# A change to a kernel

A Trainium2 kernel in raw Bass. Each change is traced through the code before it is run; then its result is given, and at the end why.

## The inputs

From the reference program:

~~~python
D_MODEL = 1024
BATCH = 1
SEQ = 1024
DEPTH = 1
DEC_BATCH = 8
DEC_SEQ = 4
PAST_LEN = 4096
PAGE_SIZE = 128
MIX_ATTN = D_MODEL // 2
N_HEADS = 8
HEAD_DIM = MIX_ATTN // N_HEADS
N_KV_HEADS = 2
GROUP = N_HEADS // N_KV_HEADS
CONV_CH = D_MODEL - MIX_ATTN
CONV_W = 31
CMP_BLOCK = 32
CMP_STRIDE = 16
CMP_HID = 2 * HEAD_DIM
SLC_BLOCK = 64
TOP_K = 16
WINDOW = 512
Q_BLOCK = 128
D_FF = 4 * D_MODEL
PLE_DIM = 256
Q_COLS = N_HEADS * HEAD_DIM
KV_COLS = 2 * N_KV_HEADS * HEAD_DIM
GATE_COLS = 3 * N_HEADS
CONV_COLS = 2 * CONV_CH
N_IN = Q_COLS + 3 * KV_COLS + GATE_COLS + CONV_COLS
EPS = 1e-6
NEG = -1e30
FORCE_BONUS = 1e4
kernel_name = "nsa_conformer_parallel_heads_step"
F32 = jnp.float32
~~~

The reference program's inputs, by name, type and shape:

~~~text
x_prompt: float32 [1, 1024, 1024]
x_sample: float32 [8, 4, 1024]
p_prompt: float32 [1, 1, 1024, 256]
p_sample: float32 [1, 8, 4, 256]
cache_cmp_kv: float32 [1, 320, 128, 2, 2, 64]
cache_slc_kv: float32 [1, 320, 128, 2, 2, 64]
cache_win_kv: float32 [1, 8, 512, 2, 2, 64]
state_conv: float32 [1, 8, 30, 512]
page_table: int32 [8, 32]
g_attn: float32 [1, 1024]
w_in: float32 [1, 1024, 2328]
w_cmp1: float32 [1, 2, 32, 64, 128]
w_cmp2: float32 [1, 2, 128, 64]
pe_cmp: float32 [1, 2, 32, 64]
conv_w: float32 [1, 31, 512]
conv_b: float32 [1, 512]
ln_conv_g: float32 [1, 512]
ln_conv_b: float32 [1, 512]
w_out: float32 [1, 1024, 1024]
g_mlp: float32 [1, 1024]
w_up: float32 [1, 1024, 4096]
w_down: float32 [1, 4096, 1024]
g_ple: float32 [1, 1024]
w_ple: float32 [1, 256, 1024]
w_ple_gate: float32 [1, 1024, 1024]
g_final: float32 [1024]
~~~

## The kernel

This version passes the check below. Parts that the changes do not touch are left out, as marked.

~~~python
from contextlib import ExitStack
import concourse.bass as bass
from concourse import mybir
ALU = mybir.AluOpType
ACT = mybir.ActivationFunctionType
AX_X = mybir.AxisListType.X
F32 = mybir.dt.float32
F32R = mybir.dt.float32r
I32 = mybir.dt.int32
ds = bass.ds
P = 128
D = 1024
KT = D // P
T = 1024
QB = T // P
B, NEW = 8, 4
SR = B * NEW
R = T + SR
# ... lines 19 to 21 left out
NPG = PAST // PAGE
N_POOL = 320
H, KVH, G, DH = 8, 2, 4, 64
PAIRS = H // KVH
KVC = 2 * KVH * DH
C, CW = 512, 31
CT = C // P
# ... lines 29 to 43 left out
def after(eng, sem, n):
    if isinstance(n, int) and n <= 0:
        return
    eng.wait_ge(sem, n)
# ... lines 48 to 52 left out
class Chip:
# ... lines 54 to 57 left out
    def at(self, name, shape, dtype, offset):
        return self.nc.alloc_sbuf_tensor_at(name, shape, dtype, offset=self.base + offset)
    def sem(self, name):
        s = self.nc.alloc_semaphore(name=name)
        self.sems.append(s)
        return s
# ... lines 64 to 67 left out
    def store(self, eng, out, in_):
        eng.dma_start(out, in_).then_inc(self.stored, 16)
# ... lines 70 to 72 left out
RSTD_OFF = 33 * K1
KCS_OFF = RSTD_OFF + 4352
VCS_OFF = KCS_OFF + 8 * K1
SMALL_OFF = VCS_OFF + 8 * K1
AREA = 58 * K1
def build_program(nc, a):
    with ExitStack() as ctx:
        c = Chip(nc, ctx)
        c.a = a
        small = [SMALL_OFF]
# ... lines 83 to 104 left out
        c.QB = keep("QB", [P, B, 32])
# ... lines 106 to 114 left out
class Weights:
    def __init__(self, c, name, off, raw_slots=1, nk=KT, split_off=None):
        self.c, self.nk, self.raw_slots = c, nk, raw_slots
        self.raw = [c.at(f"{name}_raw{s}", [P, nk, P], F32, off + 512 * nk * s) for s in range(raw_slots)]
# ... lines 119 to 126 left out
        self.free = c.sem(f"{name}_psum_free")
    def load(self, sp, t, s, parts):
        rs = s % self.raw_slots
        after(sp, self.lo_ready, t - self.raw_slots + 1)
        for index, src in parts:
            sp.dma_start(self.raw[rs][index], src).then_inc(self.loaded[rs], 16)
    def split_hi(self, act, t, s, n_parts, nk=None):
# ... lines 134 to 138 left out
        self.c.nc.scalar.activation(self.hi[s][:, 0:nk, :], self.raw[rs][:, 0:nk, :], ACT.Copy).then_inc(self.hi_ready, 1)
    def split_lo(self, pool, t, s, nk=None):
        nk = nk or self.nk
        after(pool, self.hi_ready, t + 1)
        self.c.nc.gpsimd.tensor_tensor(self.lo[s][:, 0:nk, :], self.raw[s % self.raw_slots][:, 0:nk, :],
                                       self.hi[s][:, 0:nk, :].bitcast(F32), ALU.subtract).then_inc(self.lo_ready, 1)
# ... lines 145 to 168 left out
VW, VS, VC, KC, KS, KW = range(4, 10)
TILES = [("b", 0), ("a", 0), ("kv", KC), ("b", 1), ("a", 1), ("kv", VC), ("b", 2), ("a", 2), ("kv", VS), ("b", 3), ("a", 3), ("kv", VW),
# ... lines 171 to 173 left out
NR = QB + 1
# ... lines 175 to 179 left out
NQD = NPG // 8
# ... lines 181 to 196 left out
def n_rows(r):
    return P if r < QB else SR
# ... lines 199 to 202 left out
def front(c):
# ... lines 204 to 206 left out
    c.V = c.at("V", [P, QB, 2, P], F32, B1_OFF)
    rowbuf = [c.at(f"rowbuf{s}", [P, 3 * KVC], F32, B1_OFF + 8192 + 3072 * s) for s in range(2)]
    c.Vn = c.at("Vn", [P, 2, P], F32, B1_OFF + 14336)
# ... lines 210 to 216 left out
    crow = c.at("crow", [SR, 2, C], F32, RSTD_OFF)
    gT = c.at("gT", [P, R], F32, RSTD_OFF)
    rs = c.at("ln_rs", [P, R], F32, RSTD_OFF)
    lsq = c.at("ln_sq", [P, CT, CH], F32, B1_OFF + 8192)
    x_rows = [c.at(f"x_rows{r}", [P, D], F32, PROJ_OFF + 4096 * r) for r in range(NR)]
    c.proj = c.at("proj", [P, 10, R], F32, PROJ_OFF)
    u = c.at("u", [P, CT, HIST + R], F32, U_OFF)
    us = c.at("us", [P, CT, B, HIST + NEW], F32, US_OFF)
    Ahi = c.at("Ahi", [P, KT, R], F32R, A_OFF)
    Alo = c.at("Alo", [P, KT, R], F32R, A_OFF + 33792)
    t_conv = c.at("t_conv", [CW, C], F32, W1_OFF)
# ... lines 228 to 233 left out
    s_prod = [c.at(f"sampled_prod{s}", [P, CT, B, NEW], F32, REST_OFF + 512 * s) for s in range(2)]
    peT = c.at("peT", [P, 32], F32, REST_OFF + 1024)
    ss = c.at("x_sums", [P, NR], F32, REST_OFF + 1152)
    x_rstd = c.at("x_rstd", [P, NR], F32, REST_OFF + 1216)
    warm = c.at("warm", [P, 1], F32, REST_OFF + 1280)
# ... lines 239 to 244 stand in the diff
    raw = [c.at(f"raw{s}", [P, 4, 8 * DH], F32, raw_at[s]) for s in range(4)]
    relaid = [c.at(f"relaid{s}", [P, 4, 8 * DH], F32, relaid_at[s]) for s in range(4)]
    NC = 16 * NPG // 2
    Xhi = [c.at(f"Xhi{s}", [P, 8, NC + 2], F32R, A_OFF + 8256 * s) for s in range(2)]
    Xlo = [c.at(f"Xlo{s}", [P, 8, NC + 2], F32R, A_OFF + 8256 * (2 + s)) for s in range(2)]
    hid = c.at("hid", [P, 2, NC], F32, WRAW_OFF)
    c.q = c.at("q_back", [P, PAIRS, R], F32, U_OFF)
# ... lines 252 to 254 left out
    q_dram = nc.dram_tensor("q_spill", [P, PAIRS * R], F32, kind="Internal").ap()
# ... lines 256 to 261 left out
    g_loaded, g_spread, g_kept, x_loaded = c.sem("g_loaded"), c.sem("g_spread"), c.sem("g_rows_kept"), [c.sem(f"x_rows_loaded{r}") for r in range(NR)]
# ... lines 263 to 265 left out
    read = [c.sem("bank_a_read"), c.sem("bank_b_read")]
    x_hi = c.sem("x_hi_ready")
    x_sent = [c.sem(f"x_sent{s}") for s in range(4)]
# ... lines 269 to 275 stand in the diff
    w1_late, w1_loaded, w1_hi, w1_lo, w2_loaded = c.sem("w1_late_loaded"), [c.sem("w1_loaded0"), c.sem("w1_loaded1")], c.sem("w1_hi"), c.sem("w1_lo"), c.sem("w2_loaded")
    raw_loaded = [[c.sem(f"raw_loaded_{queue}{s}") for s in range(4)] for queue in ("sp", "pool")]
    padded, pe_hi, pe_lo, bias_kept = c.sem("x_padded"), c.sem("pe_hi"), c.sem("pe_lo"), c.sem("bias_kept")
# ... lines 279 to 284 left out
    conv_taps = CT * CW
    cs_pages = a["cache_cmp_kv"].rearrange("o n (q e) c h d -> (o n) q (e c h d)", e=2)
    cp_pages = a["prompt_cmp"].rearrange("o b (n q e) c h d -> (o b n) q (e c h d)", e=2, q=DH)
    with (nc.psum_tensor("ps_p0", [P, NCH, 512], F32) as ps0, nc.psum_tensor("ps_p1", [P, NCH, 512], F32) as ps1,
          nc.psum_tensor("ps_a", [P, 512], F32) as ps_a, nc.psum_tensor("ps_b", [P, 512], F32) as ps_b, nc.Block() as block):
        ps = (ps0, ps1)
        small = (ps_a, ps_b)
        ps_x, ps_h, ps_o = (ps1[:, 0, :], ps1[:, 1, :]), (ps1[:, 2, :], ps0[:, 0, :]), (ps0[:, 1, :], ps0[:, 2, :])
        def u_ready(eng, r):
            t = TILES.index(("a", r))
            eng.wait_ge(free[t % 2], t // 2 + 1)
        def both_read(eng, name):
            for half in range(2):
                eng.wait_ge(read[half], aux(name) + 1)
        def load_quad(eng, engine_type, part, g):
            s = g % 4
            if g == 0:
                eng.wait_ge(rows_sent[0], sent_from(0, QB - 2))
                eng.wait_ge(rows_sent[1], sent_from(1, QB - 1))
            elif g == 1:
# ... lines 305 to 311 stand in the diff
            if g == 0:
                pages = [cp_pages[n:n + 1] for n in range(4 * part, 4 * part + 4)]
            else:
                b, q = (g - 1) // NQD, (g - 1) % NQD
                _, at = nc.values_load_multi_w_load_instructions(
                    c.pages[0:1, ds(b * NPG + (8 * q + 4 * part), 4)], engines=[engine_type], min_val=0, max_val=N_POOL - 1)
# ... lines 318 to 324 stand in the diff
                src = a["x_prompt"][0, P * r:P * r + P, :] if r < QB else a["x_sample"].rearrange("b t f -> (b t) f")
                sp.dma_start(x_rows[r][0:n_rows(r), :], src).then_inc(x_loaded[r], 16)
            def weights(t):
                kind, n = TILES[t]
                if kind == "q":
                    parts = [((slice(0, P), slice(0, KT), slice(DH * e, DH * e + DH)), w_in[:, :, DH * n + e * G * DH:DH * n + e * G * DH + DH]) for e in range(2)]
# ... lines 331 to 334 left out
            def store_rows(r):
                both_read(sp, f"rows{r}")
                for e, (name_p, name_s) in enumerate(kv_out):
                    src = rowbuf[r % 2][:, KVC * e:KVC * e + KVC]
                    if r < QB:
# ... lines 340 to 342 left out
                    elif e < 2:
                        sp.dma_start(a[name_s][0].rearrange("b t c h d -> (b t) (c h d)"), src[0:SR, :]).then_inc(rows_sent[r % 2], 16)
                    else:
                        for b in range(B):
                            sp.dma_start(a[name_s][0, b, WIN - NEW:WIN].rearrange("t c h d -> t (c h d)"),
                                         src[NEW * b:NEW * b + NEW, :]).then_inc(rows_sent[r % 2], 16)
            for r in X_BATCHES[0]:
                rows(r)
            weights(0)
            for r in X_BATCHES[1]:
                rows(r)
            weights(1)
            for r in X_BATCHES[2]:
                rows(r)
            for t in range(2, 16):
                weights(t)
# ... lines 359 to 391 stand in the diff
            sp.wait_ge(crow_sent, 32)
            sp.wait_ge(g_moved, 96)
            sp.wait_ge(c.q_back, 16)
        @block.gpsimd
        def _(pool):
# ... lines 397 to 406 left out
            nc.gpsimd.iota(t_i[0:DH, 12:16], pattern=[[1, PAIRS]], base=127 + 1 - 3, channel_multiplier=0).then_inc(made, 1)
            pool.wait_ge(made, 8)
            nc.gpsimd.iota(t_i[DH:P, 12:16], pattern=[[1, PAIRS]], base=127 + 5 - 3, channel_multiplier=0).then_inc(made, 1)
            pool.wait_ge(made, 9)
            nc.gpsimd.memset(u[:, :, 0:HIST], 0.0).then_inc(u_zero, 1)
            nc.gpsimd.memset(c.QB[:], 0.0).then_inc(zeroed, 1)
            pool.wait_ge(scaled, NR)
            nc.gpsimd.memset(c.Vn[:], 0.0).then_inc(zeroed, 1)
            nc.gpsimd.memset(c.VcP[:], 0.0).then_inc(zeroed, 1)
            pool.wait_ge(zeroed, 3)
            shape = [P, CT, B, NEW]
            y_s = c.y[:, :, T:R].rearrange("p k (b t) -> p k b t", t=NEW)
            def new_u(r):
                u_ready(pool, r)
                nc.gpsimd.tensor_copy(us[:, r, :, HIST:HIST + NEW], u[:, r, HIST + T:HIST + R].rearrange("p (b t) -> p b t", t=NEW)).then_inc(s_new, 1)
            def tap(k):
                if k == 0:
                    pool.wait_ge(s_new, CT)
                    both_read(pool, "state")
                    pool.wait_ge(masked, 10)
                else:
                    pool.wait_ge(s_added, k)
                w = c.conv_w[:, :, k:k + 1].rearrange("p k (o t) -> p k o t", o=1).to_broadcast(shape)
                nc.gpsimd.tensor_tensor(s_prod[k % 2][:], us[:, :, :, k:k + NEW], w, ALU.mult).then_inc(s_made, 1)
# ... lines 431 to 452 stand in the diff
                nc.gpsimd.memset(Xlo[s][:, :, 128:NC + 2].bitcast(F32), 0.0).then_inc(padded, 1)
            for g in range(4, 1 + NQD * B):
                load_quad(pool, mybir.EngineType.Pool, 1, g)
        @block.scalar
        def _(act):
# ... lines 458 to 461 left out
            for n, name in enumerate(("conv_b", "ln_conv_g", "ln_conv_b")):
                act.dma_start(t_rows[32 + n * CT:32 + (n + 1) * CT, :], a[name].rearrange("o (k p) -> (o k) p", p=P)).then_inc(loaded, 16)
# ... lines 464 to 470 left out
            def square(r):
                n = n_rows(r)
# ... lines 473 to 480 left out
            def high(r):
                n = n_rows(r)
                for half in range(2):
                    act.wait_ge(turned[half], aux(f"xn{r}") + 1)
                    nc.scalar.activation(Ahi[:, 4 * half:4 * half + 4, P * r:P * r + n], small[half][:, 0:4 * n].rearrange("p (k n) -> p k n", n=n),
                                         ACT.Copy).then_inc(x_hi, 1)
            def keep_x(r):
                n, m = n_rows(r), X_KEPT_ORDER.index(r)
                for half in range(2):
# ... lines 490 to 492 left out
                    else:
                        act.wait_ge(turned[half], aux(f"xT{r}") + 1)
                        src = small[half]
# ... lines 496 to 498 left out
                    i = nc.scalar.activation(x_out[slot][:, :, 0:n], src[:, 0:4 * n].rearrange("p (k n) -> p k n", n=n), ACT.Copy)
                    i.then_inc(x0_kept if m < 2 else read[half], 1)
                if m < 2:
                    act.wait_ge(x0_kept, 2 * m + 2)
                else:
                    both_read(act, f"xT{r}")
# ... lines 505 to 507 left out
            def keep_state():
                for s in range(2):
                    act.wait_ge(turned[s], aux("state") + 1)
                    nc.scalar.activation(us[:, :, 4 * s:4 * s + 4, 0:HIST], small[s][:, 0:480].rearrange("p (k b t) -> p k b t", k=CT, b=4),
                                         ACT.Copy).then_inc(read[s], 1)
            def keep_conv():
                for e in range(2):
                    act.wait_ge(turned[e], aux("conv") + 1)
                    nc.scalar.activation(crow[:, e, :], small[e][0:SR, :], ACT.Copy).then_inc(read[e], 1)
# ... lines 517 to 527 stand in the diff
                src = ps[t % 2][:, :, 0:CH]
                if kind == "b":
                    nc.scalar.activation(three(u[:, n, HIST:HIST + R]), src, ACT.Sigmoid).then_inc(free[t % 2], 1)
                elif kind == "kv":
                    nc.scalar.activation(three(c.proj[:, n, :]), src, ACT.Copy).then_inc(free[t % 2], 1)
# ... lines 533 to 539 stand in the diff
                    act.wait_ge(ln_scaled, NCH)
                    t = 2 * SILU_UNITS.index(n) + k // 2
                    nc.scalar.activation(c.y[:, t, :], c.y[:, t, :], ACT.Silu, bias=c.conv_v[:, 2, t:t + 1],
                                         scale=c.conv_v[:, 1, t:t + 1]).then_inc(ln_done, 1)
            def hi(n):
                for k, g in enumerate(quads_of(n)):
# ... lines 546 to 551 left out
                    nc.scalar.activation(Xhi[n % 2][:, :, 64 * k:64 * k + 64], ps_x[v % 2].rearrange("p (n j) -> p j n", j=8), ACT.Copy).then_inc(hi_ready, 1)
                    silu(n, k)
            def pe_high(cc):
                act.wait_ge(padded, 2 * cc + 1)
                act.wait_ge(masked, 11)
                nc.scalar.activation(Xhi[cc][:, :, 128:130].rearrange("p j x -> p x j"), peT[:, 16 * cc:16 * cc + 16].rearrange("p (x j) -> p x j", j=8),
                                     ACT.Copy).then_inc(pe_hi, 1)
# ... lines 559 to 561 left out
            for half in range(2):
                nc.scalar.activation(g_rows[:, 512 * half:512 * half + 512], small[half][:], ACT.Copy).then_inc(g_kept, 1)
# ... lines 564 to 581 left out
            for t in range(2, NT):
# ... lines 583 to 593 left out
                if t == 8:
                    both_read(act, "state")
                    for s in range(4):
                        act.wait_ge(x_sent[s], 16 * (5 if s < 2 else 4))
                    act.dma_start(w1raw[0][:], a["w_cmp1"][0, 0].rearrange("(j e) d n -> (e d) j n", e=2)).then_inc(w1_loaded[0], 16)
                if t == 10:
# ... lines 600 to 605 stand in the diff
                        nc.scalar.activation(c.KnT[:, e, :], c.proj[:, KS + e, T:R], ACT.Copy)
                if t == 18:
                    act.wait_ge(zeroed, 1)
                    act.wait_ge(free[1], 9)
                    act.wait_ge(free[0], 9)
                    for e in range(KVH):
                        for g in range(G):
                            h = G * e + g
                            i = nc.scalar.activation(c.QB[DH * e:DH * e + DH, :, NEW * h:NEW * h + NEW],
# ... lines 615 to 624 stand in the diff
                    epilogue(t)
            pe_high(1)
            def gelu(n):
                b = UNITS[n][0]
# ... lines 629 to 633 left out
                if b is None:
                    nc.scalar.activation(c.pe_bias[:, cc:cc + 1], ps_h[n % 2][:, 128:129], ACT.Copy).then_inc(bias_kept, 1)
# ... lines 636 to 646 left out
            for n in range(NU):
                if n:
                    hi(n)
                if n == 1:
                    act.wait_ge(w1_late, 16)
                    nc.scalar.activation(w1hi[1][:, 8:16, :], w1raw[1][:, 8:16, :], ACT.Copy).then_inc(w1_hi, 1)
# ... lines 653 to 657 left out
        def _(pe):
# ... lines 659 to 669 left out
            def begin(half, name):
                pe.wait_ge(read[half], aux(name))
            def side(name):
# ... lines 673 to 699 left out
                else:
                    n = n_rows(r)
                    pe.wait_ge(free[1], 7)
                    pe.wait_ge(free[0], 7)
# ... lines 704 to 715 left out
            def turn(n, part):
                quads = quads_of(n)
                half = len(quads) // 2
                for k in range(half * part, half * part + half):
# ... lines 720 to 724 left out
                    elif v == 0:
                        pe.wait_ge(free[1], 9)
# ... lines 727 to 731 left out
            for half in range(2):
                nc.tensor.matmul(small[half][:], c.ones[0:1, :], g_row[:, 512 * half:512 * half + 512], start=True, stop=True).then_inc(g_spread, 1)
# ... lines 734 to 761 left out
            for t in range(2, NT):
                pe.wait_ge(W.lo_ready, t + 1)
                pe.wait_ge(free[t % 2], t // 2)
# ... lines 765 to 776 left out
            def layer1(n, part):
                cc = head_of(n, 0) // 2
                w = NC
                if part == 0 and n == 0:
                    pe.wait_ge(hi_ready, 2)
                    pe.wait_ge(pe_hi, 1)
                    pe.wait_ge(w1_lo, 1)
                elif part == 0:
# ... lines 785 to 787 left out
                    if n == 1:
                        pe.wait_ge(pe_lo, 2)
                        pe.wait_ge(w1_lo, 2)
                        pe.wait_ge(free[0], 10)
                elif n == 1:
                    pe.wait_ge(w1_lo, 3)
                kinds = ((w1hi, Xhi), (w1hi, Xlo), (w1lo, Xhi))
                js = range(8 * part, 8 * part + 8)
# ... lines 796 to 809 left out
            def layer2(n):
# ... lines 811 to 814 left out
                elif n == 0:
                    pe.wait_ge(w2_loaded, 32)
                    pe.wait_ge(free[0], 10)
# ... lines 818 to 831 left out
            def norm(n):
# ... lines 833 to 838 left out
                elif 1 <= j <= NCH and step == 0:
                    pe.wait_ge(ln_added, 2 * j)
                    if j == 1:
                        pe.wait_ge(read[1], aux("rows8") + 1)
# ... lines 843 to 845 left out
            for n in range(NU):
# ... lines 847 to 853 left out
                if n == 1:
                    pe.wait_ge(free[0], 10)
# ... lines 856 to 866 left out
        def _(dve):
# ... lines 868 to 879 left out
            def constants():
# ... lines 881 to 883 left out
                V_.tensor_copy(c.conv_w[:], ps1[:, 2, 64:64 + CT * 32].rearrange("p (k w) -> p k w", w=32)[:, :, 0:CW]).then_inc(masked, 1)
                V_.tensor_copy(peT[:], ps1[:, 2, 192:224]).then_inc(masked, 1)
            def variance(r):
                x = x_rstd[0:n_rows(r), r:r + 1]
                dve.wait_ge(squared, r + 1)
                V_.tensor_scalar(x, ss[0:n_rows(r), r:r + 1], 1.0 / D, EPS, ALU.mult, ALU.add).then_inc(x_var, 1)
# ... lines 890 to 900 left out
            def low(r):
                n = n_rows(r)
                for half in range(2):
                    dve.wait_ge(x_hi, 2 * r + half + 1)
                    x = (slice(0, P), slice(4 * half, 4 * half + 4), slice(P * r, P * r + n))
                    V_.tensor_tensor(Alo[x], small[half][:, 0:4 * n].rearrange("p (k n) -> p k n", n=n), Ahi[x].bitcast(F32),
                                     ALU.subtract).then_inc(read[half], 1)
# ... lines 908 to 910 left out
            def tap():
                ks = [k for k in range(CT) if ready[0] > k and done[k] < CW]
                if not ks:
                    return
                k = min(ks, key=lambda k: (-1 if last[k] is None else last[k], k))
                n = done[k]
                y, x, w = c.y[:, k, 0:T], u[:, k, n:n + T], c.conv_w[:, k, n:n + 1]
                if n == 0:
                    if k == 0:
                        dve.wait_ge(u_zero, 1)
                    u_ready(dve, k)
                    dve.wait_ge(masked, 10)
                    i = V_.tensor_scalar(y, x, w, c.conv_v[:, 0, k:k + 1], ALU.mult, ALU.add)
                else:
                    dve.wait_ge(conv_step, last[k] + 1)
                    i = V_.scalar_tensor_tensor(out=y, in0=x, scalar=w, in1=y, op0=ALU.mult, op1=ALU.add)
                i.then_inc(conv_step, 1)
                last[k] = steps[0]
                steps[0] += 1
                done[k] += 1
            ready = [0]
            def gated(t):
                n = TILES[t][1]
                dve.wait_ge(free[(t - 1) % 2], (t - 1) // 2 + 1)
                dve.wait_ge(W.done, t + 1)
                x = three(u[:, n, HIST:HIST + R])
                V_.tensor_tensor(x, ps[t % 2][:, :, 0:CH], x, ALU.mult).then_inc(free[t % 2], 1)
                ready[0] = n + 1
            def weights_low(t):
                dve.wait_ge(W.hi_ready, t + 1)
                V_.tensor_tensor(W.lo[t % 2][:], W.raw[0][:], W.hi[t % 2][:].bitcast(F32), ALU.subtract).then_inc(W.lo_ready, 1)
# ... lines 942 to 954 left out
            for t in range(1, NT):
                if t > 1:
                    tap()
                if t + 1 < NT:
                    weights_low(t + 1)
                for m in range(0 if t == 1 else 6 if TILES[t][0] == "a" else 7):
                    tap()
                if TILES[t][0] == "a":
                    gated(t)
                if t == 12:
                    dve.wait_ge(w1_hi, 1)
                    V_.tensor_tensor(w1lo[0][:], w1raw[0][:], w1hi[0][:].bitcast(F32), ALU.subtract).then_inc(w1_lo, 1)
            while steps[0] < conv_taps:
                tap()
            def lo(n, k):
                v = turns_before(n) + k
                dve.wait_ge(hi_ready, v + 1)
                x = (slice(0, P), slice(0, 8), slice(64 * k, 64 * k + 64))
                V_.tensor_tensor(Xlo[n % 2][x], ps_x[v % 2].rearrange("p (n j) -> p j n", j=8), Xhi[n % 2][x].bitcast(F32), ALU.subtract).then_inc(lo_ready, 1)
# ... lines 974 to 984 stand in the diff
                elif g > 4:
                    dve.wait_ge(pages_turned, 4 + NQD * 4 * ((g - 5) // NQD) + 3 * NQD + (g - 5) % NQD + 1)
                for i in range(4):
                    x = V_.tensor_copy(relaid[s][:, i, :].rearrange("p (m e d) -> p m e d", e=2, d=DH),
                                       raw[s][:, i, :].rearrange("p (e m d) -> p m e d", e=2, d=DH))
                x.then_inc(relaid_ready, 1)
            def keep(n):
                b, ch = UNITS[n]
                dve.wait_ge(l2_done, n + 1)
                head = slice(DH * (ch % 2), DH * (ch % 2) + DH)
# ... lines 995 to 1001 left out
                else:
                    V_.tensor_copy(c.VcS[:, :, b, head], ps_o[n % 2][:, 0:2 * DH].rearrange("p (f d) -> p f d", d=DH)).then_inc(l2_kept, 1)
            def norm(n):
                j, step = divmod(n - FIRST_NORM, 3)
                if 0 <= j < NCH:
# ... lines 1007 to 1011 left out
                    if step == 0:
                        if j:
                            dve.wait_ge(ln_var, j)
                        else:
                            dve.wait_ge(s_added, CW)
# ... lines 1017 to 1023 stand in the diff
                        V_.scalar_tensor_tensor(out=c.y[:, :, part], in0=ps_a[:, 0:CH].rearrange("p (o n) -> p o n", o=1).to_broadcast([P, CT, CH]),
                                                scalar=-1.0 / C, in1=c.y[:, :, part], op0=ALU.mult, op1=ALU.add).then_inc(ln_centred, 1)
                    else:
# ... lines 1027 to 1031 left out
            def norm_scale(n, k):
                if n not in SCALE_UNITS or k % 2 == 0:
                    return
                j = SCALE_UNITS.index(n)
# ... lines 1036 to 1039 left out
                else:
                    dve.wait_ge(ln_stat, NCH + 2 + j)
                    V_.tensor_tensor(c.y[:, :, part], c.y[:, :, part], rs[:, part].rearrange("p (o n) -> p o n", o=1).to_broadcast([P, CT, CH]),
                                     ALU.mult).then_inc(ln_scaled, 1)
# ... lines 1044 to 1053 stand in the diff
                dve.wait_ge(padded, 2 * cc + 2)
                dve.wait_ge(pe_hi, cc + 1)
                x = (slice(0, P), slice(0, 8), slice(128, 130))
                V_.tensor_tensor(Xlo[cc][x].rearrange("p j x -> p x j"), peT[:, 16 * cc:16 * cc + 16].rearrange("p (x j) -> p x j", j=8),
                                 Xhi[cc][x].rearrange("p j x -> p x j").bitcast(F32), ALU.subtract).then_inc(pe_lo, 1)
            relay(2)
            for n in range(NU):
                b, ch = UNITS[n]
                for k, g in enumerate(quads_of(n)):
# ... lines 1063 to 1066 left out
                    elif ch == 3 and b + 1 < B and k % 2 == 1:
                        relay(g + NQD - 1)
                        relay(g + NQD)
                    norm_scale(n, k)
                if n == 1:
                    value_weights_low(1)
                if n == 2:
                    dve.wait_ge(turned[0], aux("gate") + 1)
                    dve.wait_ge(g_moved, 48)
                    V_.tensor_copy(c.gate_p[:].rearrange("p q g -> p (q g)"), ps_a[:, 0:24 * QB]).then_inc(gate_kept, 1)
# ... lines 1077 to 1081 left out
class NextNorm:
    def __init__(self, c, name, gain, x_ready, sq, before=0):
        self.c, self.gain, self.sq = c, gain, sq
        self.x_ready, self.before = x_ready, before
# ... lines 1086 to 1099 left out
    def dve(self, dve, j, s):
        c, nc = self.c, self.c.nc
        after(dve, self.hi, j + 1)
        nc.vector.scalar_tensor_tensor(out=c.Alo2[:, ds(j, 1), :].rearrange("p o r -> p (o r)"), in0=c.xT[:, ds(j, 1), :].rearrange("p o r -> p (o r)"),
                                       scalar=c.gains[:, self.gain, ds(j, 1)],
                                       in1=c.Ahi2[:, ds(j, 1), :].rearrange("p o r -> p (o r)").bitcast(F32), op0=ALU.mult, op1=ALU.subtract).then_inc(self.lo, 1)
# ... lines 1106 to 1165 left out
GRP, ROWS = 4, 32
# ... lines 1167 to 1178 left out
RAW_PLACE = (AREA + 8192, RAW_OFF, HIY_OFF, HIY_OFF + 8192, AREA)
def attend(c, ps):
    nc, a = c.nc, c.a
    S = [c.at(f"S{i}", [P, KVH, width_of(i)], F32, S_OFF + 2 * S_PLACE[i]) for i in range(QB)]
# ... lines 1183 to 1190 left out
    raw = [c.at(f"s_raw{s}", [P, 8, 256], F32, RAW_PLACE[s]) for s in range(5)]
# ... lines 1192 to 1239 left out
        at = branch_columns(i)
# ... lines 1241 to 1258 left out
    def quad_at(st, after_start):
        return next((z for z in range(NZ) if START[z] + after_start == st), None)
# ... lines 1261 to 1267 left out
    for st in range(NS):
# ... lines 1269 to 1317 left out
    raw_loaded = [c.sem(f"s_raw_loaded{s}") for s in range(5)]
# ... lines 1319 to 1324 left out
    def page(h, bb, j):
        return raw[h % 5][:, 4 * (bb % 2) + j, :]
    def on_sp(sp):
        for h in range(2 * NZ):
# ... lines 1329 to 1331 left out
            for bb in (2 * (h % 2), 2 * (h % 2) + 1):
                b = GRP * group_of(z) + bb
                if place(z) == 0:
                    sp.dma_start(raw[h % 5][:, 4 * (bb % 2):4 * (bb % 2) + 4, :], win[b]).then_inc(raw_loaded[h % 5], 16)
                else:
                    _, pages = nc.values_load_multi_w_load_instructions(
                        c.pages[0:1, ds(b * NPG + 4 * (place(z) - 1), 4)], engines=[mybir.EngineType.SP], min_val=0, max_val=N_POOL - 1)
                    for j in range(4):
                        sp.dma_start(page(h, bb, j), cache[ds(pages[j], 1)].rearrange("o t f -> (o t) f")).then_inc(raw_loaded[h % 5], 16)
    def on_pool(pool):
# ... lines 1342 to 1354 left out
        nc.gpsimd.iota(t_seq[:], pattern=[[1, B], [0, NEW]], base=0, channel_multiplier=0, **f).then_inc(iotas, 1)
        nc.gpsimd.iota(t_tok[:], pattern=[[0, B], [1, NEW]], base=0, channel_multiplier=0, **f).then_inc(iotas, 1)
# ... lines 1357 to 1392 left out
    def on_pe(pe):
# ... lines 1394 to 1406 left out
        def qk(n, ch):
# ... lines 1408 to 1410 left out
            for br, k0, w in CHUNKS[n][ch]:
                for e in range(KVH):
                    rows = slice(DH * e, DH * e + DH)
# ... lines 1414 to 1427 left out
        def pv(k):
# ... lines 1429 to 1432 left out
            for j, (br, kb, _) in enumerate(BLOCKS[n][b0:b0 + 2]):
                for e in range(KVH):
                    rows = slice(DH * e, DH * e + DH)
# ... lines 1436 to 1440 left out
        def first_scores(gr):
            s = score_banks(("f", gr))
            for bb in range(GRP):
                b = GRP * gr + bb
                rows = slice(ROWS * bb, ROWS * bb + ROWS)
# ... lines 1446 to 1453 left out
        def turn_keys(z, half):
            h = 2 * z + half
            pe.wait_ge(raw_loaded[h % 5], arrived(h))
# ... lines 1457 to 1481 left out
        def quad_values(z):
# ... lines 1483 to 1489 left out
            for j in range(4):
                for bb in range(GRP):
                    rows = slice(ROWS * bb, ROWS * bb + ROWS)
                    mm = nc.tensor.matmul(ps[rows, 0:P], PTq[:, j, rows], page(2 * z + bb // 2, bb, j)[:, P:2 * P],
                                          start=(j == 0), stop=(j == 3 and not more))
            for j, v in enumerate(more):
                for bb in range(GRP):
                    rows = slice(ROWS * bb, ROWS * bb + ROWS)
# ... lines 1498 to 1541 left out
    def on_act(act):
# ... lines 1543 to 1557 left out
        def keep(k):
            w = 2 * P * len(BLOCKS[groups[k][0]][groups[k][1]:groups[k][1] + 2])
            nc.scalar.activation(PTs[k % 4][:, 0:w], bank(("p", k))[:, 0:w], ACT.Copy).then_inc(kept[0], 1)
        def keep_keys(z, bb):
            nc.scalar.activation(KT_[bb][:], bank(("k", z, bb)), ACT.Copy).then_inc(kept[0], 1)
        def keep_weights(z):
            nc.scalar.activation(PTq[:].rearrange("p j r -> p (j r)"), bank(("q", z)), ACT.Copy).then_inc(kept[0], 1)
            if place(z) < 2:
                w = P * (3 if place(z) == 0 else 1)
                nc.scalar.activation(PTn[:].rearrange("p j r -> p (j r)")[:, 0:w], bank(("n", z))[:, 0:w], ACT.Copy).then_inc(kept[0], 1)
        def keep_o(n):
            g, i = UNITS[n]
            act.wait_ge(pv_done, n + 1)
            nc.scalar.activation(c.mixA[:, g, P * i:P * i + P], ps_O[:, 0:P], ACT.Copy).then_inc(o_kept, 1)
        def quad_exps(z):
            act.wait_ge(max_ready, z + 1)
            slope = c.row_slope[:, 0:1]
            shift = nm[:, z % 2:z % 2 + 1]
            if place(z) < 2:
                e = 1 - place(z)
                x = Snew[:, e, 0:SR]
                nc.scalar.activation(x, x, ACT.Exp, bias=shift, scale=slope, accum_out=part_sum[:, z % 2, 1:2]).then_inc(sx_done, 1)
            else:
                nc.scalar.activation(alpha[:, z % 2:z % 2 + 1], mx[:, place(z) - 1:place(z)], ACT.Exp, bias=shift, scale=slope).then_inc(sx_done, 1)
            nc.scalar.activation(Ss[z % 2][:], Ss[z % 2][:], ACT.Exp, bias=shift, scale=slope, accum_out=part_sum[:, z % 2, 0:1]).then_inc(sx_done, 1)
# ... lines 1583 to 1586 left out
        for n in range(NU):
            for j, share in enumerate(with_step(n)):
# ... lines 1589 to 1591 left out
                        keep(k)
                z = quad_at(st, 1)
                if z is not None:
                    keep_keys(z, 2)
# ... lines 1596 to 1609 stand in the diff
                    nc.scalar.activation(Pc[:], Pc[:], ACT.Exp, bias=nm[:, 2:3], scale=c.row_slope[:, 0:1], accum_out=csum[:, 0:1]).then_inc(cmp_exp, 1)
                z = quad_at(st, 0)
                if z is not None:
                    keep_keys(z, 0)
                k = y_high_at(st)
                if k is not None:
                    if k == 0:
                        act.wait_ge(t_done, turn_no["o", NZ - 2] + 1)
                    nc.scalar.activation(c.y_hi[:, k, :], c.y[:, k, :], ACT.Copy).then_inc(c.mix_hi, 1)
# ... lines 1619 to 1622 left out
        for g in range(PAIRS):
            if g == PAIRS - 1:
                keep_o(NU - 1)
                act.wait_ge(o_kept, NU)
            nc.scalar.activation(c.mix_hi_part[:, g, :], c.mixA[:, g, :], ACT.Copy).then_inc(c.mix_hi, 1)
    def on_dve(dve):
        V_ = nc.vector
# ... lines 1630 to 1693 left out
        def first_scores(gr):
            s = 2 * (score_no["f", gr] % 2)
            dve.wait_ge(qk_done, score_no["f", gr] + 1)
            V_.tensor_tensor_reduce(Snew[:, 0, 0:SR], ps_S[:, s, 256:256 + SR], Dn[:, gr, :], 1.0, -3e38, ALU.add, ALU.max, mx[:, 0:1]).then_inc(score_read, 1)
            V_.tensor_tensor_reduce(Snew[:, 1, 0:SR], ps_S[:, s, 256 + SR:256 + 2 * SR], Dn[:, gr, :], 1.0, -3e38, ALU.add, ALU.max, mx[:, 9:10]).then_inc(score_read, 1)
# ... lines 1699 to 1767 left out
        for n in range(NU):
            for j, share in enumerate(with_step(n)):
# ... lines 1770 to 1807 left out
                if k is not None:
                    dve.wait_ge(c.mix_hi, k + 1)
                    V_.tensor_tensor(c.y_lo[:, k, :], c.y[:, k, :], c.y_hi[:, k, :].bitcast(F32), ALU.subtract).then_inc(c.mix_lo, 1)
        for g in range(PAIRS):
            dve.wait_ge(c.mix_hi, CT + g + 1)
            V_.tensor_tensor(c.mix_lo_part[:, g, :], c.mixA[:, g, :], c.mix_hi_part[:, g, :].bitcast(F32), ALU.subtract).then_inc(c.mix_lo, 1)
# ... lines 1814 to 1821 left out
HID_OFF = AREA
# ... lines 1823 to 1858 left out
def out_projection(c, ps):
# ... lines 1860 to 1872 left out
    zeroed = c.sem("zeroed")
# ... lines 1874 to 1936 left out
    W, before = c.W_mlp, c.W_out
# ... lines 1938 to 1970 left out
    half = (slice(0, P), slice(0, 4))
# ... lines 1972 to 2092 left out
def embedding(c, ps):
# ... lines 2094 to 2101 left out
    rows = [c.at(f"y_rows{s}", [P, D], F32, HID_OFF + (0, 4096, 42240, 46336)[s]) for s in range(4)]
    rs = c.at("y_rs", [P, NR], F32, HID_OFF + 31232)
    W, before, ssq, sq = c.W_ple, c.W_mlp, c.rstd, c.sq
# ... lines 2105 to 2115 left out
        part = USES[n][0]
# ... lines 2117 to 2288 left out
        V_ = nc.vector
# ... lines 2290 to 2361 left out
~~~

## The check

Each version is built for the chip and then run in the instruction-level simulator with its race detector on. The run must end, and the outputs must be finite and agree with the reference within bounds. A version can fail by a data race, a semaphore race, a deadlock, NaN or inf, wrong values, a read of memory that it has not written, or a refusal by the build. The simulator fills memory that was never written with NaN and refuses most reads of bytes that still belong to an earlier tile. The race detector takes semaphore waits and drains, with what follows from them, as order. Queue order serves between TensorE's matmuls and transposes, except in the row-tile case below; on another engine it does not order a compute instruction's write after an earlier compute instruction's read, whatever the distance. It also counts as data races, when nothing orders them, two engines on one PSUM bank and 32-partition quadrant, reads included; two matmuls from different row tiles of one tiling mode into one bank and quadrant; and two Pool instructions in which different Q7 cores both read or both write the same 16 partitions, the cores being counted from each operand's start partition. A wait on an engine's compute instruction covers its earlier compute instructions. Most reads of SBUF or PSUM bytes last written under another tensor's name are refused, padding included.

## Change 1, to the kernel above

~~~diff
--- before.py
+++ after.py
@@ -239,6 +239,7 @@
     g_row = c.at("g_row", [1, D], F32, W1_OFF + 7296 + 4096)
     w1hi = [c.at("w1hi0", [P, 16, P], F32R, W1_OFF), c.at("w1hi1", [P, 16, P], F32R, A_OFF + 33792 + 16 * K1)]
     w1lo = [c.at("w1lo0", [P, 16, P], F32R, W1_OFF + 8 * K1), c.at("w1lo1", [P, 16, P], F32R, A_OFF + 33792 + 24 * K1)]
+    w1early = c.at("w1_early", [P, 8, P], F32, RSTD_OFF)
     w1raw = [c.at("w1raw0", [P, 16, P], F32, W1_OFF + 8 * K1), c.at("w1raw1", [P, 16, P], F32, A_OFF + 33792 + 24 * K1)]
     raw_at = (proj_at(VW), proj_at(VW) + 8 * K1, U_OFF, U_OFF + 8 * K1)
     relaid_at = (A_OFF + 33792, A_OFF + 33792 + 8 * K1, PROJ_OFF, PROJ_OFF + 8 * K1)
@@ -269,7 +270,7 @@
     free = [c.sem("bank0_free"), c.sem("bank1_free")]
     conv_step = c.sem("conv_step")
     u_zero, s_new, s_made, s_added = c.sem("u_zeroed"), c.sem("sampled_u_ready"), c.sem("sampled_tap_made"), c.sem("sampled_tap_added")
-    crow_sent, v_kept = c.sem("crow_sent"), c.sem("v_rows_kept")
+    crow_sent = c.sem("crow_sent")
     rows_sent = [c.sem(f"rows_sent{s}") for s in range(2)]
     zeroed, qb_ready, gate_kept, g_moved = c.sem("sampled_zeroed"), c.sem("qb_ready"), c.sem("gate_kept"), c.sem("gates_moved")
     alo_read, q_out, c.q_back = c.sem("a_lo_read"), c.sem("q_spilled"), c.sem("q_back")
@@ -305,7 +306,7 @@
                 eng.wait_ge(turned[1], aux("rows8") + 1)
             elif g == 2:
                 eng.wait_ge(conv_step, conv_taps)
-                eng.wait_ge(s_added, CW)
+                eng.wait_ge(s_new, CT)
                 eng.wait_ge(turned[1], aux("conv") + 1)
             elif g >= 4:
                 eng.wait_ge(relaid_ready, g - 3)
@@ -318,7 +319,7 @@
                 pages = [cs_pages[ds(page, 1)] for page in at]
             for n, page in enumerate(pages):
                 half, i = n % 2, 2 * part + n // 2
-                eng.dma_start(raw[s][DH * half:DH * half + DH, i, :], page.rearrange("o q f -> (o q) f")).then_inc(raw_loaded[0 if g < 2 else part][s], 16)
+                eng.dma_start(raw[s][DH * half:DH * half + DH, i, :], page.rearrange("o q f -> (o q) f")).then_inc(raw_loaded[0 if g < 4 else part][s], 16)
         @block.sync
         def _(sp):
             def rows(r):
@@ -359,33 +360,42 @@
             both_read(sp, "conv")
             sp.dma_start(a["prompt_conv"][0, 0], crow[SR - HIST:SR, 0, :]).then_inc(crow_sent, 16)
             sp.dma_start(a["sample_conv"][0, :, HIST - NEW:HIST, :], crow[:, 1, :]).then_inc(crow_sent, 16)
+            def spill_q(g):
+                t = TILES.index(("q", g))
+                sp.wait_ge(free[t % 2], t // 2 + 1)
+                sp.dma_start(q_dram[:, R * g:R * g + R], c.proj[:, g, :]).then_inc(q_out, 16)
             weights(16)
             for r in range(3):
                 store_rows(r)
+            spill_q(0)
             weights(17)
             for r in range(3, 6):
                 store_rows(r)
+            spill_q(1)
             weights(18)
             for r in range(6, 8):
                 store_rows(r)
+            spill_q(2)
             sp.wait_ge(pages_loaded, 16)
             for g in (1, 0):
                 for part in range(2):
                     load_quad(sp, mybir.EngineType.SP, part, g)
             store_rows(8)
-            sp.wait_ge(free[0], 9)
-            sp.wait_ge(free[1], 9)
-            sp.dma_start(q_dram, c.proj[:, 0:PAIRS, :].rearrange("p g r -> p (g r)")).then_inc(q_out, 16)
-            load_quad(sp, mybir.EngineType.SP, 0, 2)
-            load_quad(sp, mybir.EngineType.SP, 0, 3)
+            spill_q(3)
+            for g in (2, 3):
+                for part in range(2):
+                    load_quad(sp, mybir.EngineType.SP, part, g)
+            load_quad(sp, mybir.EngineType.SP, 0, 4)
             sp.wait_ge(free[0], 10)
             for e in range(3):
                 sp.dma_start(g_dram[e].rearrange("g (b h t) -> h (g b) t", h=H, t=NEW),
                              gT[H * e:H * e + H, T:R].rearrange("h (b t) -> h b t", t=NEW)).then_inc(g_moved, 16)
+            for g in (5, 6):
+                load_quad(sp, mybir.EngineType.SP, 0, g)
             sp.wait_ge(g_moved, 48)
             for e in range(3):
                 sp.dma_start(c.gate_s[:, :, e], g_dram[e].rearrange("g p -> p g"), allow_slow_non_contiguous=True).then_inc(g_moved, 16)
-            for g in range(4, 1 + NQD * B):
+            for g in range(7, 1 + NQD * B):
                 load_quad(sp, mybir.EngineType.SP, 0, g)
             sp.wait_ge(relaid_ready, NQD * B)
             sp.dma_start(c.q[:].rearrange("p g r -> p (g r)"), q_dram).then_inc(c.q_back, 16)
@@ -431,22 +441,11 @@
                 pool.wait_ge(s_made, k + 1)
                 other = y_s if k else c.conv_v[:, 0, :].rearrange("p (k o t) -> p k o t", o=1, t=1).to_broadcast(shape)
                 nc.gpsimd.tensor_tensor(y_s, s_prod[k % 2][:], other, ALU.add).then_inc(s_added, 1)
-            def rows_v(r):
-                both_read(pool, f"rows{r}")
-                out = c.V[:, r, :, :] if r < QB else c.Vn[0:SR, :, :]
-                nc.gpsimd.tensor_copy(out, rowbuf[r % 2][0:n_rows(r), 256:768].rearrange("p (e f) -> p e f", e=2)[:, :, P:2 * P]).then_inc(v_kept, 1)
             for r in range(CT):
                 new_u(r)
-            for k in range(12):
+            for k in range(CW):
                 tap(k)
-            for r in range(NR):
-                rows_v(r)
-                for k in range(12 + 2 * r, 14 + 2 * r):
-                    tap(k)
-            tap(CW - 1)
             pool.wait_ge(pages_loaded, 16)
-            for g in range(2, 4):
-                load_quad(pool, mybir.EngineType.Pool, 1, g)
             pool.wait_ge(W.done, NT)
             for s in range(2):
                 nc.gpsimd.memset(Xhi[s][:, :, 128:NC + 2].bitcast(F32), 0.0).then_inc(padded, 1)
@@ -517,11 +516,14 @@
             def keep_rows(r):
                 n = n_rows(r)
                 if r >= 2:
-                    act.wait_ge(v_kept, r - 1)
                     act.wait_ge(rows_sent[r % 2], sent_from(r % 2, r - 2))
+                if r == QB:
+                    act.wait_ge(zeroed, 3)
                 for half, (o, w) in enumerate(((0, 512), (512, 256))):
                     act.wait_ge(turned[half], aux(f"rows{r}") + 1)
-                    nc.scalar.activation(rowbuf[r % 2][0:n, o:o + w], small[half][0:n, 0:w], ACT.Copy).then_inc(read[half], 1)
+                    values = c.V[:, r, half, :] if r < QB else c.Vn[0:SR, half, :]
+                    nc.scalar.activation(rowbuf[r % 2][0:n, o:o + w], small[half][0:n, 0:w], ACT.Copy)
+                    nc.scalar.activation(values, small[half][0:n, w - P:w], ACT.Copy).then_inc(read[half], 1)
             def epilogue(t):
                 kind, n = TILES[t]
                 act.wait_ge(W.done, t + 1)
@@ -533,7 +535,7 @@
                 elif kind == "q":
                     nc.scalar.activation(three(c.proj[:, n, :]), src, ACT.Copy, scale=c.qscale[:, n:n + 1]).then_inc(free[t % 2], 1)
                 elif kind == "gate":
-                    act.wait_ge(crow_sent, 32)
+                    act.wait_ge(w1_lo, 2)
                     nc.scalar.activation(three(gT[0:3 * H, :]), ps[t % 2][0:3 * H, :, 0:CH], ACT.Sigmoid).then_inc(free[t % 2], 1)
             def silu(n, k):
                 if n in SILU_UNITS and k % 2 == 1:
@@ -600,6 +602,8 @@
                     act.wait_ge(w1_loaded[0], 16)
                     nc.scalar.activation(w1hi[0][:], w1raw[0][:], ACT.Copy).then_inc(w1_hi, 1)
                 if t == 14:
+                    act.wait_ge(crow_sent, 32)
+                    act.dma_start(w1early[:], a["w_cmp1"][0, 1, 0:16].rearrange("(j e) d n -> (e d) j n", e=2)).then_inc(w1_loaded[1], 16)
                     act.wait_ge(free[0], 7)
                     act.wait_ge(free[1], 7)
                     for e in range(2):
@@ -615,10 +619,9 @@
                                                      c.proj[DH * e:DH * e + DH, g, T:R].rearrange("p (b t) -> p b t", t=NEW), ACT.Copy)
                     i.then_inc(qb_ready, 1)
                     act.wait_ge(alo_read, 1)
-                    act.dma_start(w1raw[1][:, 0:8, :], a["w_cmp1"][0, 1, 0:16].rearrange("(j e) d n -> (e d) j n", e=2)).then_inc(w1_loaded[1], 16)
                     act.dma_start(w1raw[1][:, 8:16, :], a["w_cmp1"][0, 1, 16:32].rearrange("(j e) d n -> (e d) j n", e=2)).then_inc(w1_late, 16)
                     act.wait_ge(w1_loaded[1], 16)
-                    nc.scalar.activation(w1hi[1][:, 0:8, :], w1raw[1][:, 0:8, :], ACT.Copy).then_inc(w1_hi, 1)
+                    nc.scalar.activation(w1hi[1][:, 0:8, :], w1early[:], ACT.Copy).then_inc(w1_hi, 1)
                     hi(0)
                     pe_high(0)
                 if TILES[t][0] != "a":
@@ -974,11 +977,11 @@
             def relay(g):
                 s = g % 4
                 for part in range(2):
-                    after(dve, raw_loaded[part][s], 64 * (g // 4 + 1) + (64 - 128 * part if s < 2 else 0))
+                    after(dve, raw_loaded[part][s], 64 * (g // 4 + 1) + 64 - 128 * part)
                 if g == 0:
                     dve.wait_ge(alo_read, 1)
                 elif g == 2:
-                    dve.wait_ge(q_out, 16)
+                    dve.wait_ge(q_out, 16 * PAIRS)
                     dve.wait_ge(qb_ready, 1)
                 elif g == 4:
                     dve.wait_ge(pages_turned, 4)
@@ -1017,7 +1020,6 @@
                             dve.wait_ge(conv_step, conv_taps)
                             dve.wait_ge(rows_sent[0], sent_from(0, QB))
                             dve.wait_ge(rows_sent[1], sent_from(1, QB))
-                            dve.wait_ge(v_kept, NR)
                         added(c.y[:, :, part], 2 * j + 1)
                     elif step == 1:
                         dve.wait_ge(ln_summed, j + 1)
@@ -1044,10 +1046,11 @@
             def value_weights_low(half):
                 dve.wait_ge(w1_hi, 2 + half)
                 js = slice(8 * half, 8 * half + 8)
-                V_.tensor_tensor(w1lo[1][:, js, :], w1raw[1][:, js, :], w1hi[1][:, js, :].bitcast(F32), ALU.subtract).then_inc(w1_lo, 1)
+                raw = (w1early[:], w1raw[1][:, js, :])[half]
+                V_.tensor_tensor(w1lo[1][:, js, :], raw, w1hi[1][:, js, :].bitcast(F32), ALU.subtract).then_inc(w1_lo, 1)
             relay(0)
+            value_weights_low(0)
             relay(1)
-            value_weights_low(0)
             lo(0, 0)
             lo(0, 1)
             for cc in range(2):
@@ -1596,14 +1599,14 @@
                 z = weighed_at(st)
                 if z is not None:
                     keep_weights(z)
+                z = quad_at(st, 2)
+                if z is not None:
+                    quad_exps(z)
                 for m, ch in late:
                     exps(m, ch)
                 if j == 0 and n:
                     keep_o(n - 1)
                 late = [(n + 2, ch) for ch in share]
-                z = quad_at(st, 2)
-                if z is not None:
-                    quad_exps(z)
                 gr = chosen_at(st, 1)
                 if gr is not None:
                     act.wait_ge(cmp_ready, gr + 1)
~~~

### Trace

1. Hunks in order.
   - `w1early`: new [P, 8, P] F32, 4096 B at `RSTD_OFF`.
   - `v_kept` removed.
   - `load_quad`, g == 2: waits `s_new` CT, not `s_added` CW. All loads with g < 4 count on `raw_loaded[0]`.
   - SP: four `spill_q` DMAs into `q_dram`; both parts of quads 2 and 3 on SP; quads 4 to 6 moved around the gate DMAs.
   - Pool: `rows_v` and its loads of quads 2 and 3 removed; taps run straight.
   - `keep_rows`: ACT writes `c.V` / `c.Vn` from PSUM, with a `zeroed` wait at r == QB.
   - Gate epilogue: waits `w1_lo` 2 instead of `crow_sent`.
   - ACT t == 14: waits `crow_sent` 32 and loads `w1early`. ACT t == 18: `w1hi[1][:, 0:8]` comes from it.
   - `relay`: new thresholds and `q_out` 64. DVE norm drops `v_kept`.
   - `value_weights_low(0)` reads `w1early` and precedes `relay(1)`.
   - Attention ACT: `quad_exps` moves ahead of the late `exps` and `keep_o`.

2. Does `w1early` fit and respect its neighbours? `KCS_OFF = RSTD_OFF + 4352`, so 4096 B fits. `crow` is [32, 2, 512], also 4096 B. Its two outgoing DMAs each add 16 to `crow_sent`, and ACT waits 32 before issuing the load, so both reads are over. Whether an unprinted tensor also sits there cannot be told from the printed lines.

3. Can ACT stall at t == 14 on `crow_sent`? SP sends crow after `weights(15)` and before `weights(16)`.
   - The single-slot raw buffer makes `weights(15)` wait `lo_ready` 15, that is `weights_low(14)`, which DVE issues at t = 13. That needs the hi split of tile 14. PE tile 14 needs the same split.
   - The ACT split calls are unseen, but the body prints nothing after the 14 and 18 blocks except the epilogue.
   - `both_read(sp, "conv")` comes before `weights(16)`, so `keep_conv` has to be in ACT's earlier part, at t = 14 at the latest, for the base ordering to run.
   
   No printed cycle appears.

4. Who overwrites `w1early`? `gT`, in the gate epilogue, at t = 18. Tile numbers: twelve printed tiles, two more kv tiles at 12 and 13 (rows8 on PE waits both `free` at 7), q at 14 to 17, gate at 18 (`free[0]` 10).
   - `w1_lo` counts t == 12 as 1 and `value_weights_low(0)` as 2. The latter waits `w1_hi` 2, raised by the ACT copy that reads `w1early`. So `w1_lo` 2 covers both the ACT and the DVE read.
   - `rs`, later at the same base, follows from there.

5. Does the new wait in `epilogue(18)` close a cycle? DVE reaches `value_weights_low(0)` after its taps and `relay(0)`.
   - `relay(0)` needs quad 0, which SP loads after rows 6 and 7 are stored and rows8 is turned.
   - ACT runs `hi(0)` before this epilogue, and `hi(0)` consumes PE's turn of the relaid quad 0, so ACT already sits behind `relay(0)`.
   - The `w1_hi` 2 increment comes before `hi(0)`. Placing the low part before `relay(1)` means nothing further is needed.
   
   The epilogue can go on.

6. `w1lo[1][:, 0:8]` is at A_OFF + 33792 + 24 KiB, formerly `Alo`. DVE waits `alo_read` in `relay(0)`. The late DMA fills only 8:16, under `w1raw1`; its ACT read waits `w1_late` 16, and `value_weights_low(1)` waits `w1_hi` 3. No byte is read under a foreign name.

7. `raw_loaded` arithmetic, 64 per four DMAs.
   - g = 0..3: eight DMAs on semaphore [0][s] give 128. The waits are 64 + 64 = 128 for part 0 and 0 for part 1, which `after` skips.
   - g = 4: part 0 waits 192 = 128 + 64; part 1 waits 64, Pool's first four.
   - g = 31 (s = 3): 64·8 + 64 = 576 = 128 + 7·64, and part 1 waits 448.
   - g = 32: 640 and 512, also exact.
   
   The next load of a slot waits `relaid_ready` g − 3, after the relay that waited for the full count. No mixed satisfaction arises.

8. Quads 2 and 3 overwrite `u`: 16384 B of 4·1086·4 = 17376 B. Pool taps read `us`, not `u`. So `s_new` covers Pool, provided `US_OFF` is not inside those 16384 B; that line is left out, and `us` has its own offset name. Quad 3 follows quad 2 on SP behind the same waits.

9. `spill_q(g)` waits that q tile's epilogue: t = 14 gives `free[0]` 8, t = 17 gives `free[1]` 9. Columns R·g to R·g + R match the old layout. `relay(2)` waits 16·4 = 64 before writing over proj q, plus `qb_ready`. The reload into `c.q` waits `relaid_ready` 32, behind DVE's `q_out` wait, so the DRAM read is ordered. Spills 0 and 1 precede `weights(17)` and `weights(18)`; with q0 and q1 at 14 and 15 those epilogues are past. Their order in `TILES` is unprinted.

10. SP's later order: quad 4 waits `relaid_ready` 1; then `free[0]` 10, supplied by step 5; quads 5 and 6 wait 2 and 3. `relay(2)` needs quad 2, already issued, plus `lo(0, ·)` and both pe parts. `pe_high(1)` runs after `epilogue(18)`, and `padded` comes from Pool after its taps and W.done. None needs the second gate DMAs. DVE waits only `g_moved` 48, which the first three supply.

11. `keep_rows` columns. Old: 256:768 split in two, upper halves 384:512 and 640:768. New: half 0 takes w − P:w = 384:512, and half 1 takes 128:256 of bank b, row columns 640:768. Shapes are [n, 128] both ways, PSUM to SBUF F32 on ACT, which is legal.
   - `read[half]` is raised by the second activation, and a wait on it covers the first, so `store_rows` may read rowbuf.
   - `Vn` lies under Pool's memset; `zeroed` 3 counts QB, Vn and VcP. V is 8192 B and ends where rowbuf starts.

12. Removed `v_kept` in the norm: `lsq` spans B1_OFF + 8192 to 13824, over rowbuf, below Vn at 14336. Rowbuf's only remaining reader is SP's DMA, and `rows_sent` up to QB is waited for. What held V's bytes earlier is unprinted.

13. `quad_exps` moved. It waits `max_ready` z + 1 and touches `Snew`, `Ss`, `alpha` and `part_sum`, which the visible `keep_o` does not. A cycle would need DVE to await this step's late `exps` or `keep_o` before producing `max_ready`. A race could come from a consumer of `exps` or `keep_o` relying on `sx_done`, or from `quad_exps` having relied on their waits. The bodies of `exps` and DVE's steps are left out; nothing printed supports either, so this stays the largest open risk.

14. Weighing: no certain fault is found. The riskiest new access is `gT` over `w1early`, closed by `act.wait_ge(w1_lo, 2)`. If it fails, a deadlock at the moved `quad_exps` or at the t == 14 wait is likeliest. The forecast is a pass.

Verdict before the run: it passes the check (chance of passing: 73 in 100).

### Result

The version passed the check. It also gave the right result on a Trainium2 chip.

## Why change 1 passed

A near version failed with a data race:

~~~text
RaceCondition: Single-core race (core 0)
WRITE(raw2_127) without proper synchronization with prior op READ(u_96) which is Pool instruction #19, but this WRITE is only synchronized with Pool instructions through #18. The current op is SDMA packets on HWDGE queue of SP (qSPDynamicHW) engines 0,1,2,3,4,5,6,7,8,9,10,11,12,13,14,15 (#103 on engine 0).
Prior Instruction I-2352 :  PL TensorCopy wait:S[bank1_free]>=1 out=[dt.float32@us_97_set+30:[[1088, 128], [34, 8], [1, 4]]] in=[dt.float32@u_96_set+1054:[[4344, 128], [1, 32]]]  update:S[sampled_u_ready]++1
[cut]
~~~

From that version to this one:

~~~diff
--- before.py
+++ after.py
@@ -307,4 +307,5 @@
             elif g == 2:
                 eng.wait_ge(conv_step, conv_taps)
+                eng.wait_ge(s_new, CT)
                 eng.wait_ge(turned[1], aux("conv") + 1)
             elif g >= 4:
~~~

The place most likely to break is the early reuse of `u`. Quad 2 is loaded into `raw[2]` at `U_OFF`, and this change replaces `s_added` CW with `eng.wait_ge(s_new, CT)`.

Pool's taps read `us`, so their end is no longer needed. Its four `new_u` copies do read `u`, and each raises `s_new`. The count of 4 therefore shows that all of them are done. The DVE taps are covered by `conv_step`, and PE's conv turns by `turned[1]`. Quad 3 has no branch of its own, but the sync queue issues it after quad 2's waits.

The near version lacked only the `s_new` line. Its message names the SP DMA writing `raw2_127` and the Pool TensorCopy I-2352 reading `u_96` at element 1054. That is `new_u(0)`, bytes 4216 to 4343, inside the 8192 B of `raw2`. The copies for channels 1 and 2 start at bytes 8560 and 12904, in quad 3's slot, so they were likely exposed too (not run separately). Channel 3's starts at 17248, past 16384.

The deciding rule comes from the check and the message: a DMA write after another engine's read needs a wait that covers that read. Neither the DVE nor the PE wait covers Pool's copy. The run on the chip was also right.

The trace in hindsight. The forecast was right. Step 8 decided it: it lists the last readers of `u`, sees that Pool's taps read `us`, and closes Pool's copies with `s_new` 4. Step 14 instead ranks `gT` over `w1early` as the riskiest access.

Steps 3, 9, 12 and 13 rested partly on left-out lines: where `keep_conv` runs, the q order in `TILES`, what held V's bytes earlier, and the bodies of `exps` and the DVE steps. Step 8 left open whether `US_OFF` lies clear of the overwritten bytes. The pass settles these doubts for the simulator's check. The chip run adds a right result.

To carry over. When a wait that guards reuse of a buffer is weakened to start a load earlier, list every engine that still reads the old buffer, copies into side buffers included, and find a wait that covers each one's last read.
